# A change to a kernel

A Trainium2 kernel in Tile. Each change is traced through the code before it is run; then its result is given, and at the end why.

## The inputs

From the reference program:

~~~python
D_MODEL = 1024
BATCH = 1
SEQ = 1024
DEPTH = 2
N_EVEN = (DEPTH + 1) // 2
N_ODD = DEPTH // 2
LRU_WIDTH = D_MODEL // 2
LRU_HEADS = 8
LRU_HEAD_DIM = LRU_WIDTH // LRU_HEADS
LRU_CONV = 4
LRU_C = 8.0
LRU_MIN_RAD = 0.9
LRU_MAX_RAD = 0.999
SC_WIDTH = D_MODEL // 2
SC_CONV = 3
EVEN_IN = 2 * LRU_WIDTH + 3 * SC_WIDTH
SGU_WIDTH = D_MODEL // 2
SGU_HEADS = 8
SGU_HEAD_DIM = SGU_WIDTH // SGU_HEADS
CHUNK = 128
FOX_HEADS = 8
FOX_HEAD_DIM = 64
FOX_WIDTH = FOX_HEADS * FOX_HEAD_DIM
Q_BLOCK = 128
ODD_IN = 2 * SGU_WIDTH + 3 * FOX_WIDTH + FOX_HEADS
D_FF = 2816
FFN_CONV = 3
EPS = 1e-6
kernel_name = "hybrid_rglru_shortconv_sgu_fox_block"
_drawn_inputs = setup_inputs
def setup_inputs(seed: int = 0) -> dict:
    key = jax.random.key(seed)
    ks = jax.random.split(key, 32)
    f32 = jnp.float32
    def dense(k, shape, fan_in):
        return jax.random.normal(k, shape, f32) * fan_in ** -0.5
    def gain(k, shape):
        return 1.0 + 0.05 * jax.random.normal(k, shape, f32)
    def bias(k, shape):
        return 0.1 * jax.random.normal(k, shape, f32)
    a_c = jax.random.uniform(ks[9], (N_EVEN, LRU_WIDTH), f32, LRU_MIN_RAD, LRU_MAX_RAD)
    s_base = a_c ** (1.0 / LRU_C)
    lru_lambda = jnp.log(s_base) - jnp.log1p(-s_base)
    return {
        "x": jax.random.normal(ks[0], (BATCH, SEQ, D_MODEL), f32),
        "mix0_norm": gain(ks[1], (N_EVEN, D_MODEL)),
        "mix0_w_in": dense(ks[2], (N_EVEN, D_MODEL, EVEN_IN), D_MODEL),
        "lru_conv_w": dense(ks[3], (N_EVEN, LRU_CONV, LRU_WIDTH), LRU_CONV),
        "lru_conv_b": bias(ks[4], (N_EVEN, LRU_WIDTH)),
        "lru_wa": dense(ks[5], (N_EVEN, LRU_HEADS, LRU_HEAD_DIM, LRU_HEAD_DIM), LRU_HEAD_DIM),
        "lru_ba": bias(ks[6], (N_EVEN, LRU_WIDTH)),
        "lru_wx": dense(ks[7], (N_EVEN, LRU_HEADS, LRU_HEAD_DIM, LRU_HEAD_DIM), LRU_HEAD_DIM),
        "lru_bx": bias(ks[8], (N_EVEN, LRU_WIDTH)),
        "lru_lambda": lru_lambda,
        "sconv_w": dense(ks[10], (N_EVEN, SC_CONV, SC_WIDTH), SC_CONV),
        "sconv_b": bias(ks[11], (N_EVEN, SC_WIDTH)),
        "mix0_w_out": dense(ks[12], (N_EVEN, LRU_WIDTH + SC_WIDTH, D_MODEL), LRU_WIDTH + SC_WIDTH),
        "mix1_norm": gain(ks[13], (N_ODD, D_MODEL)),
        "mix1_w_in": dense(ks[14], (N_ODD, D_MODEL, ODD_IN), D_MODEL),
        "sgu_norm": gain(ks[15], (N_ODD, SGU_WIDTH)),
        "sgu_w": dense(ks[16], (N_ODD, SGU_HEADS, CHUNK, CHUNK), CHUNK),
        "sgu_b": 1.0 + bias(ks[17], (N_ODD, SGU_HEADS, CHUNK)),
        "fox_bf": bias(ks[18], (N_ODD, FOX_HEADS)),
        "mix1_w_out": dense(ks[19], (N_ODD, SGU_WIDTH + FOX_WIDTH, D_MODEL), SGU_WIDTH + FOX_WIDTH),
        "ffn_norm": gain(ks[20], (DEPTH, D_MODEL)),
        "ffn_up": dense(ks[21], (DEPTH, D_MODEL, 2 * D_FF), D_MODEL),
        "ffn_conv_w": dense(ks[22], (DEPTH, FFN_CONV, 2 * D_FF), FFN_CONV),
        "ffn_conv_b": bias(ks[23], (DEPTH, 2 * D_FF)),
        "ffn_down": dense(ks[24], (DEPTH, D_FF, D_MODEL), D_FF),
        "final_norm": gain(ks[25], (D_MODEL,)),
    }
def setup_inputs(seed=0):
    import zlib
    import numpy as np
    out = dict(_drawn_inputs(seed))
    spreads = {}
    factors = {'lru_ba': 6.802, 'lru_bx': 4.326, 'sgu_norm': 5.299, 'fox_bf': 4.769}
    for name, (base, spread) in spreads.items():
        noise = np.random.default_rng([zlib.crc32(name.encode()), seed]).standard_normal(out[name].shape)
        drawn = base * np.exp(spread * noise) if base else spread * noise
        out[name] = __import__('jax').numpy.asarray(drawn.astype(out[name].dtype))
    for name, factor in factors.items():
        out[name] = (out[name] * factor).astype(out[name].dtype)
    return out
~~~

## The kernel

This version passes the check below. Parts that the changes do not touch are left out, as marked.

~~~python
from contextlib import ExitStack, nullcontext
import concourse.bass as bass
import concourse.tile as tile
from concourse import mybir
from concourse.masks import make_identity
from concourse._compat import with_exitstack
F32 = mybir.dt.float32
F32R = mybir.dt.float32r
AF = mybir.ActivationFunctionType
ALU = mybir.AluOpType
AX = mybir.AxisListType
PSUM = bass.MemoryType.PSUM
DRAM = bass.MemoryType.DRAM
P = 128
T = 1024
H = 512
D = 1024
DC = 8
NH = 8
HD = 64
DFF = 2816
NF = DFF // P
EPS = 1e-6
LEAD = 16
TICK = 5
BANKS = {"S": 2, "pf": 3, "pt": 2, "acc": 1}
LAG = 2
EARLY = 3
NTH = 3
NWST = 2
MARKS = [LEAD, 49, 84, 122, 163, 200, 243, 263, 300]
LRU_C = 8.0
GROUPS = {0: [(0, 8), (8, 6), (14, 8)], 1: [(0, 8), (8, 6), (14, 4), (18, 4)]}
HALF = (slice(0, H), slice(H, T))
START = [(a[0], int(a[1])) for a in "r0 r1 s0 r2 s1 p0 r3 s2 p1 s3 p2 w0 p3".split()]
A_STEPS = ((), (0,), (1,), (2,), (3,), (4,), (5,), (6, 7))
def run(*gens):
    for g in gens:
        for _ in g:
            pass
def weave(main, fill, pace, done=0, stop=None):
    for pos in main:
        want = pace(pos)
        while done < want and fill is not None:
            if next(fill, "end") == "end":
                fill = None
            done += 1
        if stop is not None and pos >= stop:
            break
    if fill is not None:
        run(fill)
class Weights:
    def __init__(self, nc, pool, plan):
        self.nc, self.pool, self.plan = nc, pool, plan
        self.eng = nc.vector
        self.more = None
        self.raw, self.ready = [], {}
        self.n_dma = self.n_conv = self.n_get = self.n_take = 0
        self.n_ring = 0
    def _dma(self):
        n = NWST + (self.more is not None)
        while self.n_dma < min(self.n_conv + n, len(self.plan)):
            key, ap = self.plan[self.n_dma]
            k, m = ap.shape[1], ap.shape[2]
            if self.more is not None and self.n_dma % 3 == 2:
                w = self.more.tile([P, DC, P], F32, tag="wst2", name=f"wst{self.n_dma}")
            else:
                w = self.pool.tile([P, DC, P], F32, tag="wst", bufs=NWST, name=f"wst{self.n_dma}")
            self.nc.sync.dma_start(w[:, :k, :m], ap)
            self.raw.append((w, k, m))
            self.n_dma += 1
    def pair(self):
        n = self.n_ring
        self.n_ring += 1
        if self.more is not None and n % 5 > 2:
            return [self.more.tile([P, DC, P], F32R, tag=t, bufs=2, name=f"{t}x{n}")
                    for t in ("wh2", "wl2")]
        return [self.pool.tile([P, DC, P], F32R, tag=t, bufs=3, name=f"{t}{n}")
                for t in ("wh", "wl")]
    def ahead(self, depth=3, eng=None):
        self._dma()
        while self.n_conv < min(self.n_get + depth, len(self.plan)):
# ... lines 83 to 85 left out
            wh, wl = self.pair()
            self.nc.scalar.copy(wh[:, :k, :m], w[:, :k, :m])
            (eng or self.eng).tensor_tensor(
                wl[:, :k, :m], w[:, :k, :m], wh[:, :k, :m].bitcast(F32), op=ALU.subtract)
# ... lines 90 to 93 left out
    def get(self, key, depth=3):
        assert self.plan[self.n_get][0] == key, (self.plan[self.n_get][0], key)
        self.ahead(depth)
        r = self.ready.pop(self.n_get)
        self.n_get += 1
        return r
    def take(self, key):
        assert self.plan[self.n_take][0] == key + "*", (self.plan[self.n_take][0], key)
        self._dma()
        self.n_take += 1
        return self.raw[self.n_take - 1][0]
    def done(self):
        self.n_conv += 1
        self.n_get += 1
        self._dma()
@with_exitstack
def trunk(ctx: ExitStack, tc: tile.TileContext, x, mix0_norm, mix0_w_in, lru_conv_w, lru_conv_b,
# ... lines 111 to 117 left out
    def win(w, c0):
        return w[0, :, c0:c0 + P].rearrange("(k p) m -> p k m", p=P)
# ... lines 120 to 133 left out
        def dn(h, f0, n):
            for oc in range(DC):
                plan.append((f"{ly}d{h}{f0}{oc}",
                             ffn_down[ly, f0 * P:(f0 + n) * P, oc * P:(oc + 1) * P]
                             .rearrange("(k p) m -> p k m", p=P)))
# ... lines 139 to 151 left out
        def p_sgu(c):
            plan.append((f"1g{c}", win(mix1_w_in, 512 + c * P)))
            plan.append((f"1u{c}", win(mix1_w_in, c * P)))
        def p_qkv(c):
            for i, nm in enumerate("qkv"):
                plan.append((f"1{nm}{c}", win(mix1_w_in, 1024 + 512 * i + c * P)))
# ... lines 158 to 167 left out
    cp = ctx.enter_context(tc.tile_pool(name="const", bufs=1))
    wpool = ctx.enter_context(tc.tile_pool(name="wp", bufs=1))
    tmp = ctx.enter_context(tc.tile_pool(name="tmp", bufs=1))
    dram = ctx.enter_context(tc.tile_pool(name="dr", bufs=1, space=DRAM))
    W = Weights(nc, wpool, plan)
    def t4(name):
        return tmp.tile([P, T], F32, tag="t4", bufs=4, name=name)
    def t2(name):
        return tmp.tile([P, H], F32, tag="t2", bufs=4, name=name)
    def pbig(name):
        return psum["big"].tile([P, T], F32, tag="big", name=name)
    psum = {}
    def open_psum(name):
        psum["one"] = None
        psum["cms"] = [tc.tile_pool(name=f"{t}{name}", bufs=n, space=PSUM)
                       for t, n in (("big", 2), ("sml", 4))]
        psum["big"], psum["sml"] = [cm.__enter__() for cm in psum["cms"]]
    def close_psum():
        for cm in psum["cms"][::-1]:
            cm.__exit__(None, None, None)
    open_psum("a")
    def psml(name):
        if psum["one"]:
            return psum["one"](name)
        return psum["sml"].tile([P, H], F32, tag="sml", name=name)
    eps = cp.tile([P, 1], F32, name="eps")
    dve.memset(eps, EPS)
    junk = cp.tile([P, 1], F32, name="junk")
    act.activation(junk, eps, AF.Abs_reciprocal_sqrt)
    ident = cp.tile([P, P], F32, name="ident")
    make_identity(nc, ident)
    ones = cp.tile([P, P], F32, name="ones")
    pool.memset(ones, 1.0 / D)
    def load_rows(name, groups):
        n = sum(r for _, r in groups)
        raw = t2(f"raw_{name}")[:, :P]
        at, offs = 0, []
        for ap, r in groups:
            nc.sync.dma_start(raw[at:at + r, :], ap)
            offs.append(at)
            at += r
        t = cp.tile([P, n], F32, name=f"par_{name}")
        return t, offs, raw, n
    def turn_rows(t, offs, raw, n):
        ps = psml("pt")
        pe.transpose(ps[:, :n], raw[:n, :], ident[:n, :n])
        dve.tensor_copy(t, ps[:, :n])
        return t
    def r1(ap):
        return ap.rearrange("a (c p) -> (a c) p", p=P)
    AH = cp.tile([P, DC, T], F32R, name="AH")
    AL = cp.tile([P, DC, T], F32R, name="AL")
    st = {"hT": None, "pool": None}
    def open_h(name):
        st["pool"] = tc.tile_pool(name=f"h_{name}", bufs=1, side="right")
        p = st["pool"].__enter__()
        st["hT"] = p.tile([P, DC, T], F32, name=f"hT_{name}")
    def close_h():
        st["pool"].__exit__(None, None, None)
        st["hT"] = None
    hdr = dram.tile([P, DC, T], F32, name="hdr")
    class Norm:
        def __init__(self, half, gcol, name, put=False):
            self.h, self.gcol, self.name = half, gcol, f"{name}{half}"
            self.put = put
            self.hT = st["hT"]
            self.ss = None
        def sq(self, c):
            s = HALF[self.h]
            t = self.ss = (t2(f"ss_{self.name}") if c == 0 else self.ss)
            if c == 0:
                act.activation(t, self.hT[:, c, s], AF.Square)
            else:
                q = t2(f"sq_{self.name}{c}")
                act.activation(q, self.hT[:, c, s], AF.Square)
                dve.tensor_tensor(t, t, q, op=ALU.add)
        def rstd(self):
            ps = psml(f"ms_{self.name}")
            pe.matmul(ps, ones, self.ss, start=True, stop=True)
            r0, q = t2(f"r0_{self.name}"), t2(f"q_{self.name}")
            act.activation(r0, ps, AF.Abs_reciprocal_sqrt, bias=eps)
            dve.scalar_tensor_tensor(q, ps, EPS, r0, op0=ALU.add, op1=ALU.mult)
            dve.scalar_tensor_tensor(q, q, -0.5, r0, op0=ALU.mult, op1=ALU.mult)
            dve.scalar_tensor_tensor(r0, q, 1.5, r0, op0=ALU.add, op1=ALU.mult)
            self.r = r0
        def chunk(self, c, eng=None):
            s = HALF[self.h]
            y = self.hT[:, c, s] if self.put else t2(f"y_{self.name}{c}")
            dve.scalar_tensor_tensor(y, self.hT[:, c, s], self.gcol(c), self.r,
                                     op0=ALU.mult, op1=ALU.mult)
            split(AH[:, c, s], AL[:, c, s], y, eng or (pool if c % 2 else dve))
        def rest(self):
            self.rstd()
            for c in range(DC):
                self.chunk(c, dve)
    def rsqrt_set():
        act.activation(junk, eps, AF.Abs_reciprocal_sqrt)
    def split(h, l, src, eng=None):
        return (act.copy(h, src),
                (eng or dve).tensor_tensor(l, src, h.bitcast(F32), op=ALU.subtract))
    def proj_half(ps, w, s, hook=None):
        wh, wl = w
        for k in range(DC):
            for i, (a, b) in enumerate(((wh, AH), (wh, AL), (wl, AH))):
                pe.matmul(ps, a[:, k], b[:, k, s], start=(k == 0 and i == 0),
                          stop=(k == DC - 1 and i == 2))
            if k == 3 and hook is not None:
                hook()
    def proj(key):
        w = W.get(key)
        ps = pbig(key)
        for s in HALF:
            proj_half(ps[:, s], w, s)
        return ps
    def proj_two(k1, k2, hook=None, between=None):
        w1, w2 = W.get(k1), W.get(k2)
        p1, p2 = pbig(k1), pbig(k2)
        for h, s in enumerate(HALF):
            for p_, w in ((p1, w1), (p2, w2)):
                proj_half(p_[:, s], w, s, hook)
                hook = None
            if h == 0 and between is not None:
                between()
        return p1, p2
    def conv(dst, src, taps, bias):
        n = len(taps)
        act.activation(dst, src, AF.Identity, scale=taps[n - 1], bias=bias)
        for j in range(n - 2, -1, -1):
            dl = n - 1 - j
            dve.scalar_tensor_tensor(dst[:, dl:], src[:, :T - dl], taps[j], dst[:, dl:],
                                     op0=ALU.mult, op1=ALU.add)
    def cols(t, off, n=1):
        return lambda c: t[:, off + c:off + c + 1]
    order = [s for s in ("mix0", "ffn0", "mix1", "ffn1") if s in stages] + ["fin"]
    sp_cm = tc.tile_pool(name="start", bufs=1)
    spl = sp_cm.__enter__()
    g0 = spl.tile([P, D], F32, name="g0")
    xs_, last = [], {}
    class Start:
        def __init__(self, half):
            self.h = half
            self.ss = spl.tile([P, 4, 4], F32, name=f"sss{half}")
        def load(self, tt):
            xt = spl.tile([P, D], F32, tag="x", bufs=5, name=f"x{tt}")
            nc.sync.dma_start(xt, x[tt * P:(tt + 1) * P, :])
            xs_.append(xt)
        def root(self, tt):
            y = t4(f"xn{tt}")
            sm = self.ss[:, tt % 4]
            v, r, q = sm[:, 1:2], sm[:, 2:3], sm[:, 3:4]
            act.activation(y, xs_[tt], AF.Square, accum_out=sm[:, 0:1])
            dve.tensor_scalar(v, sm[:, 0:1], 1.0 / D, EPS, op0=ALU.mult, op1=ALU.add)
            act.activation(r, v, AF.Abs_reciprocal_sqrt)
            dve.tensor_tensor(q, v, r, op=ALU.mult)
            dve.scalar_tensor_tensor(q, q, -0.5, r, op0=ALU.mult, op1=ALU.mult)
            dve.scalar_tensor_tensor(r, q, 1.5, r, op0=ALU.add, op1=ALU.mult)
            return y, r
        def scale(self, tt, y, r):
            dve.scalar_tensor_tensor(y, xs_[tt], r, g0, op0=ALU.mult, op1=ALU.mult)
        def put(self, tt, y):
            for q_ in range(2):
                ps = psml(f"xp{tt}{q_}")
                for i in range(4):
                    c = 4 * q_ + i
                    pe.transpose(ps[:, i * P:(i + 1) * P], y[:, c * P:(c + 1) * P], ident)
                src = ps.rearrange("p (i t) -> p i t", i=4)
                dst = slice(4 * q_, 4 * q_ + 4), slice(tt * P, (tt + 1) * P)
                last["act"] = act.copy(AH[:, dst[0], dst[1]], src)
                last["dve"] = dve.tensor_tensor(
                    AL[:, dst[0], dst[1]], src, AH[:, dst[0], dst[1]].bitcast(F32),
                    op=ALU.subtract)
        def rest(self):
            t0 = 4 * self.h
            if self.h == 0:
                warm = psml("warm")
                for _ in range(12):
                    pe.matmul(warm[:, :P], ident, ident, start=True, stop=True)
            ys = {}
            for op, i in START:
                if op == "r":
                    ys[i] = self.root(t0 + i)
                elif op == "s":
                    self.scale(t0 + i, *ys[i])
                elif op == "p":
                    self.put(t0 + i, ys[i][0])
                elif self.h == 0:
                    W.ahead(1, pool)
            if self.h == 1:
                turn_rows(*par_rows)
                sp_cm.__exit__(None, None, None)
    norm = [Start(0), Start(1)]
    for tt in range(4):
        norm[0].load(tt)
        if tt == 0:
            nc.sync.dma_start(g0, mix0_norm.partition_broadcast(P))
    W._dma()
    par_rows = load_rows("a", [
        (r1(mix0_norm), 8), (lru_conv_w[0].rearrange("k (c p) -> (k c) p", p=P), 16),
        (r1(lru_conv_b), 4), (r1(lru_ba), 4), (r1(lru_bx), 4), (r1(lru_lambda), 4),
        (sconv_w[0].rearrange("k (c p) -> (k c) p", p=P), 12), (r1(sconv_b), 4),
        (r1(mix1_norm), 8), (r1(ffn_norm), 16),
        (final_norm.rearrange("(c p) -> c p", p=P), 8), (sgu_b[0], 8)])
    par, o = par_rows[:2]
    (o_n0, o_lw, o_lb, o_ba, o_bx, o_lam, o_sw, o_sb, o_n1, o_fn, o_fin, o_gb) = o
    gcols = {"mix0": cols(par, o_n0), "mix1": cols(par, o_n1), "ffn0": cols(par, o_fn),
             "ffn1": cols(par, o_fn + 8), "fin": cols(par, o_fin)}
    for tt in range(4, 8):
        norm[0].load(tt)
    norm[0].rest()
    class Out:
        def __init__(self, ly):
            self.ly = ly
            open_h(f"o{ly}")
            self.hT = st["hT"]
            if ly:
                for s in HALF:
                    for c in range(DC):
                        nc.sync.dma_start(self.hT[:, c, s], hdr[:, c, s])
            g = gcols[order[order.index(f"mix{ly}") + 1]]
            self.norms = [Norm(h, g, f"no{ly}", put=True) for h in range(2)]
        def residual(self, oc):
            xc = t4(f"xc{oc}").rearrange("p (n c) -> p n c", n=DC)
            nc.sync.dma_start(xc, x[:, oc * P:(oc + 1) * P].rearrange("(n p) c -> p n c", p=P))
            for h in range(2):
                ps = psml(f"xr{oc}{h}")
                for i in range(4):
                    pe.transpose(ps[:, i * P:(i + 1) * P], xc[:, 4 * h + i], ident)
                act.copy(self.hT[:, oc, HALF[h]], ps)
        def evict(self, ps, h, oc):
            s, hT = HALF[h], self.hT
            if h == 1 and oc == 0:
                self.norms[0].rstd()
            dve.tensor_tensor(hT[:, oc, s], ps, hT[:, oc, s], op=ALU.add)
            nc.sync.dma_start(hdr[:, oc, s], hT[:, oc, s])
            self.norms[h].sq(oc)
            for c in A_STEPS[oc] if h else ():
                self.norms[0].chunk(c)
        def block(self, h, oc):
            ps = psml(f"op{self.ly}{h}{oc}")
            proj_half(ps, W.get(f"{self.ly}o{h}{oc}"), HALF[h])
            return ps
    def out_proj0(y_rest):
        o_ = Out(0)
        turn_cw = load_cw(0)
        o_.residual(0)
        for oc in range(DC):
            w = W.get(f"0o0{oc}")
            if oc < DC - 1:
                o_.residual(oc + 1)
            ps = psml(f"op00{oc}")
            proj_half(ps, w, HALF[0])
            if oc == 0:
                y_rest()
                rsqrt_set()
            if oc == 3:
                turn_cw()
            o_.evict(ps, 0, oc)
        for oc in range(DC):
            o_.evict(o_.block(1, oc), 1, oc)
        return o_.norms
    cw = {}
    def load_cw(ly):
        w = [ffn_conv_w[ly, k].rearrange("(c p) -> c p", p=P) for k in range(3)]
        b = ffn_conv_b[ly].rearrange("(c p) -> c p", p=P)
        rows = (load_rows(f"c{ly}0", [(w[0], 44), (w[1], 44)]),
                load_rows(f"c{ly}1", [(w[2], 44), (b, 44)]))
        def turn():
            cw[ly] = [turn_rows(*r) for r in rows]
        return turn
    hid = [dram.tile([P, NF, T], F32, name=f"hid{i}") for i in range(2)]
    def ffn(ly, norms):
        after = order[order.index(f"ffn{ly}") + 1]
        taps = [cols(cw[ly][0], 0), cols(cw[ly][0], 44), cols(cw[ly][1], 0)]
        bias = cols(cw[ly][1], 44)
        fp = tc.tile_pool(name=f"ffn{ly}", bufs=1)
        pl = fp.__enter__()
        TH = pl.tile([P, 3, 4, H], F32R, name=f"TH{ly}")
        TL = pl.tile([P, 3, 4, H], F32R, name=f"TL{ly}")
        fd_cm = tc.tile_pool(name=f"fd{ly}", bufs=1)
        fd = fd_cm.__enter__()
        A0, A1 = HALF
        Y = {"11": [t[:, 0:4, A0] for t in (AH, AL)], "21": [t[:, 4:8, A0] for t in (AH, AL)],
             "22": [t[:, 4:8, A1] for t in (AH, AL)], "1": [t[:, 0:4, A1] for t in (AH, AL)],
             "2": [t[:, 0] for t in (TH, TL)], "3": [t[:, 1] for t in (TH, TL)],
             "4": [t[:, 2] for t in (TH, TL)]}
        w2 = [None]
        ws = {}
        def prep_a(f):
            w = ws[f] = {"g": W.take(f"{ly}g{f}"), "v": W.take(f"{ly}v{f}"), "a": W.pair()}
            split(*w["a"], w["g"])
        def prep_s(f, n):
            w = ws[f]
            g, v = w["g"], w["v"]
            if n == 0:
                s1 = w["s1"] = (t2(f"s1{ly}{f}") if w2[0] is None else
                                w2[0].tile([P, H], F32, tag="s1", bufs=2, name=f"s1{ly}{f}")
                                ).rearrange("p (k m) -> p k m", k=4)
                dve.tensor_tensor(s1, v[:, 0:4], v[:, 4:8], op=ALU.add)
                dve.tensor_tensor(v[:, 0:4], g[:, 0:4], v[:, 0:4], op=ALU.subtract)
            else:
                dve.tensor_tensor(g[:, 0:4], w["s1"], g[:, 0:4], op=ALU.subtract)
                dve.tensor_tensor(g[:, 4:8], g[:, 4:8], g[:, 0:4], op=ALU.subtract)
        def prep_b(f):
            w = ws[f]
            w["b"] = W.pair()
            low = split(*w["b"], w["g"])[1]
            W.done()
            return low
        def prep_c(f):
            w = ws[f]
            w["c"] = W.pair()
            split(*w["c"], w["v"])
            W.done()
        def prep_d(f):
            w = ws[f]
            w["d"] = [fd.tile([P, 4, P], F32R, tag=t, name=f"{t}{ly}{f}") for t in ("dh", "dl")]
            split(*w["d"], w["s1"])
        def prod(ps, x, k0, y, first=True):
            (xh, xl), (yh, yl) = x, Y[y]
            for k in range(4):
                for i, (a, b) in enumerate(((xh, yh), (xh, yl), (xl, yh))):
                    last = pe.matmul(ps, a[:, k0 + k], b[:, k],
                                     start=(first and k == 0 and i == 0),
                                     stop=(k == 3 and i == 2), skip_group_check=True)
            return last
        def t4x(name):
            return w2[0].tile([P, T], F32, tag="t4x", bufs=2, name=name)
        class Tail:
            def __init__(self, f, g, v):
                self.f, self.g, self.v = f, g, v
            def ident(self):
                f, new = self.f, t4x if w2[0] is not None else t4
                self.cg, self.cv = new(f"cg{ly}{f}"), new(f"cv{ly}{f}")
                act.activation(self.cg, self.g, AF.Identity, scale=taps[2](f), bias=bias(f))
                act.activation(self.cv, self.v, AF.Identity, scale=taps[2](NF + f),
                               bias=bias(NF + f))
            def tap(self, dst, src, c, j):
                dl = 2 - j
                dve.scalar_tensor_tensor(dst[:, dl:], src[:, :T - dl], taps[j](c), dst[:, dl:],
                                         op0=ALU.mult, op1=ALU.add)
            def conv_g(self):
                for j in (1, 0):
                    self.tap(self.cg, self.g, self.f, j)
            def silu(self):
                act.activation(self.cg, self.cg, AF.Silu)
            def conv_v(self, j):
                self.tap(self.cv, self.v, NF + self.f, j)
            def end(self):
                dve.tensor_tensor(self.cv, self.cv, self.cg, op=ALU.mult)
                nc.sync.dma_start(hid[ly][:, self.f], self.cv)
            def rest(self):
                self.conv_g()
                self.silu()
                self.conv_v(1)
                self.conv_v(0)
                self.end()
            def whole(self):
                self.ident()
                self.rest()
        p0 = proj_two(f"{ly}g0", f"{ly}v0", norms[1].rest)
        prep_a(1)
        prep_s(1, 0)
        prep_s(1, 1)
        y11, y21, y12, y22 = (st["hT"][:, a, s] for s in HALF
                              for a in (slice(0, 4), slice(4, 8)))
        tt2 = [t4(f"T2{i}{ly}").rearrange("p (k t) -> p k t", k=2) for i in range(2)]
        ks = slice(0, 2), slice(2, 4)
        dve.tensor_tensor(y11, y12, y11, op=ALU.subtract)
        for k, t in zip(ks, tt2):
            dve.tensor_tensor(t, y22[:, k], y11[:, k], op=ALU.subtract)
            t2h, t2l = split(TH[:, 0, k], TL[:, 0, k], t)
        prep_b(1)
        first = [t4(f"{n}0{ly}") for n in "gv"]
        act.copy(first[0], p0[0])
        prep_d(1)
        def tokens(p1):
            with tc.issue_after(t2h.ins), tc.issue_after(t2l.ins):
                _, t1l = split(*Y["1"], y11)
                dve.tensor_tensor(y12[:, ks[0]], y22[:, ks[0]], y12[:, ks[0]], op=ALU.subtract)
            with tc.issue_after(p1.ins), tc.issue_after(t1l.ins):
                dve.tensor_tensor(y12[:, ks[1]], y22[:, ks[1]], y12[:, ks[1]], op=ALU.subtract)
                split(TH[:, 1, ks[0]], TL[:, 1, ks[0]], y12[:, ks[0]])
                prep_c(1)
                split(TH[:, 1, ks[1]], TL[:, 1, ks[1]], y12[:, ks[1]])
                act.copy(first[1], p0[1])
                for k, t in zip(ks, tt2):
                    dve.tensor_tensor(y21[:, k], y21[:, k], t, op=ALU.subtract)
                    _, t4l = split(TH[:, 2, k], TL[:, 2, k], y21[:, k])
            close_h()
            w2_cm = tc.tile_pool(name=f"w2{ly}", bufs=1)
            W.more = w2[0] = w2_cm.__enter__()
            return w2_cm, t4l
        prev = Tail(0, *first)
        slots = [(AH[:, c], AL[:, c]) for c in range(DC)]
        th6, tl6 = (t.rearrange("p a b t -> p (a b t)").rearrange("p (s t) -> p s t", t=T)
                    for t in (TH, TL))
        slots += [(th6[:, c], tl6[:, c]) for c in range(6)]
        def stage(f, slot):
            r = t4(f"hr{ly}{f}")
            nc.sync.dma_start(r, hid[ly][:, f])
            split(*slots[slot], r)
        w = ws[1]
        X, R, YZ = psml(f"X{ly}1"), psml(f"R{ly}1"), pbig(f"YZ{ly}1")
        y_, z_ = YZ[:, HALF[0]], YZ[:, HALF[1]]
        g, v = t4(f"g{ly}1"), t4(f"v{ly}1")
        prod(X, w["a"], 0, "11")
        p1 = t2(f"p1{ly}1")
        w2_cm, t4l = tokens(act.copy(p1, X))
        with tc.issue_after(t4l.ins):
            prep_a(2)
        prod(y_, w["a"], 4, "21")
        dve.tensor_tensor(g[:, HALF[0]], y_, p1, op=ALU.add)
        prod(R, w["b"], 4, "22")
        prod(X, w["b"], 0, "2", False)
        u2 = t2(f"u2{ly}1")
        act.copy(u2, X)
        m5 = prod(z_, w["d"], 0, "1")
        prep_s(2, 0)
        with tc.issue_after(m5.ins):
            prod(X, w["c"], 0, "3", False)
        u3 = t2(f"u3{ly}1")
        act.copy(u3, X)
        prep_s(2, 1)
        prep_d(2)
        dve.tensor_tensor(v[:, HALF[1]], z_, u3, op=ALU.add)
        dve.tensor_tensor(u2, z_, u2, op=ALU.add)
        dve.tensor_tensor(g[:, HALF[1]], R, u2, op=ALU.add)
        b2l = prep_b(2)
        p4 = prod(X, w["c"], 4, "4", False)
        act.copy(v[:, HALF[0]], X)
        with tc.issue_after(b2l.ins):
            prep_c(2)
            prev.whole()
        prev = Tail(1, g, v)
        prev.ident()
        for f in range(2, NF):
            w, nxt = ws.pop(f), f + 1 if f + 1 < NF else None
            X = psml(f"X{ly}{f}")
            YZ = pbig(f"YZ{ly}{f}")
            y_, z_ = YZ[:, HALF[0]], YZ[:, HALF[1]]
            g, v = t4(f"g{ly}{f}"), t4(f"v{ly}{f}")
            with tc.issue_after(p4.ins) if f == 2 else nullcontext():
                prod(X, w["a"], 0, "11")
            p1 = t2(f"p1{ly}{f}")
            act.copy(p1, X)
            if nxt:
                prep_a(nxt)
            prev.conv_g()
            prod(y_, w["a"], 4, "21")
            prev.silu()
            dve.tensor_tensor(g[:, HALF[0]], y_, p1, op=ALU.add)
            prev.conv_v(1)
            prod(X, w["b"], 0, "2", False)
            u2 = t2(f"u2{ly}{f}")
            act.copy(u2, X)
            prev.conv_v(0)
            prev.end()
            prod(z_, w["d"], 0, "1")
            p5 = t2(f"p5{ly}{f}")
            act.copy(p5, z_)
            if nxt:
                prep_s(nxt, 0)
            prod(X, w["c"], 0, "3", False)
            u3 = t2(f"u3{ly}{f}")
            act.copy(u3, X)
            if nxt:
                prep_s(nxt, 1)
                prep_d(nxt)
            else:
                for c in range(4):
                    stage(c, c)
            dve.tensor_tensor(v[:, HALF[1]], p5, u3, op=ALU.add)
            prod(z_, w["b"], 4, "22", False)
            dve.tensor_tensor(g[:, HALF[1]], z_, u2, op=ALU.add)
            if nxt:
                prep_b(nxt)
            prod(X, w["c"], 4, "4", False)
            act.copy(v[:, HALF[0]], X)
            if nxt:
                prep_c(nxt)
            prev = Tail(f, g, v)
            prev.ident()
        W.ahead(2)
        for c in range(4, 8):
            stage(c, c)
        prev.rest()
        W.more = w2[0] = None
        w2_cm.__exit__(None, None, None)
        fd_cm.__exit__(None, None, None)
        open_h(f"f{ly}")
        hT = st["hT"]
        for c in range(DC):
            nc.sync.dma_start(hT[:, c], hdr[:, c])
        def down(h, tag, f0, a, oc):
            wh, wl = W.get(f"{ly}d{tag}{f0}{oc}")
            for s in (HALF if h is None else (HALF[h],)):
                ps = psml(f"dp{ly}{f0}{oc}{s.start}")
                n = len(a)
                for k in range(n):
                    ah, al = a[k]
                    for i, (p_, q_) in enumerate(((wh, ah), (wh, al), (wl, ah))):
                        pe.matmul(ps, p_[:, k], q_[:, s], start=(k == 0 and i == 0),
                                  stop=(k == n - 1 and i == 2))
                dve.tensor_tensor(hT[:, oc, s], ps, hT[:, oc, s], op=ALU.add)
        def finish(f0, a):
            n = len(a)
            ws = [[t.rearrange("p k m -> p (k m)") for t in W.get(f"{ly}t{f}")]
                  for f in range(f0, NF - 1)]
            raw = t4("wlast")
            nc.sync.dma_start(raw, ffn_down[ly, (NF - 1) * P:NF * P, :])
            split(*slots[8], raw)
            ws.append(slots[8])
            fin_cm = tc.tile_pool(name="fin", bufs=1)
            pl = fin_cm.__enter__()
            gf = pl.tile([P, D], F32, name="gf")
            nc.sync.dma_start(gf, final_norm.rearrange("(a d) -> a d", a=1).partition_broadcast(P))
            rsqrt_set()
            def residual(tt):
                r = t4(f"res{tt}")
                for q in range(2):
                    ps = psml(f"rt{tt}{q}")
                    for i in range(4):
                        pe.transpose(ps[:, i * P:(i + 1) * P],
                                     hT[:, 4 * q + i, tt * P:(tt + 1) * P], ident)
                    act.copy(r[:, HALF[q]], ps)
                return r
            def part(ps, tt, k0, k1):
                ts_ = slice(tt * P, (tt + 1) * P)
                for s in HALF:
                    for k in range(k0, k1):
                        (ah, al), (wh, wl) = a[k], ws[k]
                        for i, (p_, q_) in enumerate(((ah, wh), (al, wh), (ah, wl))):
                            pe.matmul(ps[:, s], p_[:, ts_], q_[:, s], start=(k == 0 and i == 0),
                                      stop=(k == n - 1 and i == 2), skip_group_check=True)
            def out_tile(tt, ps, r):
                o_ = t4(f"o{tt}")
                sm = pl.tile([P, 4], F32, tag="fsm", bufs=3, name=f"fsm{tt}")
                ss, v, rt, q = (sm[:, i:i + 1] for i in range(4))
                dve.tensor_tensor(r, ps, r, op=ALU.add)
                act.activation(o_, r, AF.Square, accum_out=ss)
                dve.tensor_scalar(v, ss, 1.0 / D, EPS, op0=ALU.mult, op1=ALU.add)
                act.activation(rt, v, AF.Abs_reciprocal_sqrt)
                dve.tensor_tensor(q, v, rt, op=ALU.mult)
                dve.scalar_tensor_tensor(q, q, -0.5, rt, op0=ALU.mult, op1=ALU.mult)
                dve.scalar_tensor_tensor(rt, q, 1.5, rt, op0=ALU.add, op1=ALU.mult)
                for s in HALF:
                    dve.scalar_tensor_tensor(o_[:, s], r[:, s], rt, gf[:, s],
                                             op0=ALU.mult, op1=ALU.mult)
                    nc.sync.dma_start(out[tt * P:(tt + 1) * P, s], o_[:, s])
            res = [residual(0), residual(1)]
            ps = [pbig("f0"), pbig("f1")]
            for tt in range(2):
                part(ps[tt], tt, 0, n - 1)
            for tt in range(DC):
                if tt >= 2:
                    ps.append(pbig(f"f{tt}"))
                    part(ps[tt], tt, 0, n - 1)
                part(ps[tt], tt, n - 1, n)
                out_tile(tt, ps[tt], res[tt])
                if tt + 2 < DC:
                    res.append(residual(tt + 2))
            fin_cm.__exit__(None, None, None)
        new = None
        plans = {0: (slots[0:8], [(8 + i, 8 + i) for i in range(6)]),
                 8: (slots[8:14], [(14 + i, i) for i in range(8)]),
                 14: (slots[0:8] if ly == 0 else slots[0:4], []),
                 18: (slots[4:8], [])}
        for f0, n in GROUPS[ly]:
            a, todo = plans[f0]
            if f0 + n < NF:
                for oc in range(DC):
                    down(None, "x", f0, a, oc)
                    for f, c in todo[oc:oc + 1]:
                        stage(f, c)
            elif ly:
                finish(f0, a)
            else:
                new = [Norm(0, gcols[after], f"nf{ly}"), Norm(1, gcols[after], f"nf{ly}")]
                rsqrt_set()
                for h in range(2):
                    for oc in range(DC):
                        down(h, str(h), f0, a, oc)
                        if after.startswith("mix"):
                            nc.sync.dma_start(hdr[:, oc, HALF[h]], hT[:, oc, HALF[h]])
                        if h == 1 and oc == 0:
                            new[0].rstd()
                            W.eng = pool
                        new[h].sq(oc)
                        for c in A_STEPS[oc] if h else ():
                            new[0].chunk(c)
        W.eng = dve
        fp.__exit__(None, None, None)
        return new
    def mix0(norms):
        pxa, pga = proj_two("0xa0", "0ga0", between=norms[1].rest)
        yp = tc.tile_pool(name="y0", bufs=1)
        ypl = yp.__enter__()
        Y = ypl.tile([P, DC, T], F32, name="Y0")
        lp = tc.tile_pool(name="l0", bufs=1)
        pl = lp.__enter__()
        small = pl.tile([P, 40], F32, name="lsm")
        lam = par[:, o_lam:o_lam + 4]
        al_, th, e, s_, s2, acc, sp4 = (small[:, 4 * i:4 * i + 4] for i in range(7))
        act.activation(al_, lam, AF.Abs)
        act.activation(th, al_, AF.Tanh, scale=1.0 / 32)
        dve.tensor_scalar(e, th, 1.0, None, op0=ALU.add)
        dve.reciprocal(e, e)
        dve.tensor_scalar(th, th, -1.0, 1.0, op0=ALU.mult, op1=ALU.add)
        dve.tensor_tensor(e, e, th, op=ALU.mult)
        for _ in range(4):
            dve.tensor_tensor(e, e, e, op=ALU.mult)
        dve.tensor_scalar(s_, e, 2.0, None, op0=ALU.add)
# ... lines 780 to 791 left out
        for nm, wsrc in (("a", lru_wa), ("x", lru_wx)):
# ... lines 793 to 798 left out
            h_ = pl.tile([P, 4, P], F32R, name=f"gwh{nm}")
            l_ = pl.tile([P, 4, P], F32R, name=f"gwl{nm}")
            with tc.issue_after(last["act"].ins), tc.issue_after(last["dve"].ins):
                split(h_, l_, raw)
            gw.append((h_, l_))
        def lt(name, bufs=1, dt=F32):
            return pl.tile([P, T], dt, tag=name[:-1], bufs=bufs, name=name)
        def gate(name, w, c, xh, xl):
            out_ = []
            for hh, s in enumerate(HALF):
                ps = psml(f"{name}{hh}")
                for i, (a, b) in enumerate(((w[0], xh), (w[0], xl), (w[1], xh))):
                    pe.matmul(ps, a[:, c], b[:, s], start=i == 0, stop=i == 2)
                out_.append((ps, s))
            return out_
# ... lines 814 to 817 left out
        def y_put(c, h):
            split(AH[:, c, HALF[h]], AL[:, c, HALF[h]], Y[:, c, HALF[h]])
        for c in range(4):
# ... lines 821 to 831 left out
            cpr = t4(f"cpr{c}")
            act.copy(cpr, pcp)
            pra = gate(f"ra{c}", gw[0], c, xh, xl)
            pix = gate(f"ix{c}", gw[1], c, xh, xl)
# ... lines 836 to 865 left out
        lp.__exit__(None, None, None)
        r = out_proj0(lambda: [y_put(c, 1) for c in range(DC)])
        yp.__exit__(None, None, None)
        return r
    def mix1(norms):
        close_h()
        close_psum()
        ps_cm = tc.tile_pool(name="ps1", bufs=1, space=PSUM)
        psp = ps_cm.__enter__()
        keep_cm, rest_cm = (tc.tile_pool(name=n, bufs=1) for n in ("l1k", "l1r"))
        keep, rest = keep_cm.__enter__(), rest_cm.__enter__()
        lo, hi = slice(0, HD), slice(HD, P)
        def bank(tag, name):
            return psp.tile([P, H], F32, tag=tag, bufs=BANKS[tag], name=name)
        def pfill(name):
            return bank("pf", name)
        def ptask(name):
            return bank("pf", name)
        psum["one"] = pfill
        pend = []
        def after(n, fn):
            pend.append([n, fn])
        def tick():
            due = []
            for t in pend:
                t[0] -= 1
                if t[0] == 0:
                    due.append(t)
            for t in due:
                pend.remove(t)
                t[1]()
# ... lines 897 to 912 left out
        fraw = rest.tile([P, DC, NH], F32, name="fraw")
        pool.dma_start(fraw, mix1_w_in[0, :, 2560:2568].rearrange("(k p) m -> p k m", p=P))
        fst = rest.tile([P, DC, 16], F32R, name="fst")
        split(fst[:, :, 0:8], fst[:, :, 8:16], fraw)
        bf = rest.tile([8, 1], F32, name="bf")
        pool.dma_start(bf, fox_bf.rearrange("a h -> h a"))
        sel = rest.tile([16, 8], F32, name="sel")
        dve.tensor_tensor(sel, ident[0:16, 0:8], ident[0:16, 8:16], op=ALU.add)
        cdr = dram.tile([NH, T], F32, name="cdr")
        ydr = dram.tile([P, DC, T], F32, name="ydr")
# ... lines 923 to 925 left out
        def f_half(hh):
            pf = pfill(f"f{hh}")
            for k in range(DC):
                for i, b in enumerate((AH, AL)):
                    pe.matmul(pf[0:16], fst[:, k], b[:, k, HALF[hh]], start=(k == 0 and i == 0),
                              stop=(k == DC - 1 and i == 1))
            rows = t2(f"frow{hh}")
            act.copy(rows[0:16], pf[0:16])
            f_rows.append(rows)
        def f_end():
            for hh, s in enumerate(HALF):
                pg = bank("acc", f"fl{hh}")
                pe.matmul(pg[0:8], sel, f_rows[hh][0:16], start=True, stop=True)
                dve.tensor_scalar(lx[0:8, s], pg[0:8], bf, None, op0=ALU.add)
            act.activation(cr[0:8], lx[0:8], AF.Abs)
            act.activation(cr[0:8], cr[0:8], AF.Sigmoid)
            act.activation(cr[0:8], cr[0:8], AF.Ln)
            dve.scalar_tensor_tensor(lx[0:8], lx[0:8], 0.0, cr[0:8], op0=ALU.min, op1=ALU.add)
            dve.tensor_tensor_scan(cr[0:8], on8[0:8], lx[0:8], 0.0, op0=ALU.mult, op1=ALU.add)
            nc.sync.dma_start(cdr, cr[0:8])
        stk, cbs = {}, {}
        def load_c(h_):
            cbs[h_] = (keep if h_ % 2 else rest).tile([P, T], F32, tag="cb", name=f"cb{h_}")
            nc.sync.dma_start(cbs[h_], cdr[h_:h_ + 1, :].partition_broadcast(P))
        def qkv(pr, first=False):
            e, o_ = 2 * pr, 2 * pr + 1
            sides = ((e, lo, hi), (o_, hi, lo))
            def stack(tag, h_, shape):
                if (tag, h_) not in stk:
                    p_, n_ = (keep, 1) if h_ % 4 == 3 else (rest, 3 if tag == "qs" else 2)
                    stk[tag, h_] = p_.tile(shape, F32R, tag=tag, bufs=n_, name=f"{tag}{h_}")
                return stk[tag, h_]
            def tail_q(ps, s, hh):
                for h_, r, nr in sides:
                    q = stack("qs", h_, [P, T])
                    act.activation(q[r, s], ps[r], AF.Copy, scale=-(HD ** -0.5))
                    dve.scalar_tensor_tensor(q[nr, s], ps[r], -(HD ** -0.5),
                                             q[r, s].bitcast(F32), op0=ALU.mult, op1=ALU.subtract)
            def tail_k(ps, s, hh):
                for h_, r, nr in sides:
                    k_, l_ = stack("kh", h_, [P, T]), stack("kl", h_, [P, T])
                    act.copy(k_[r, s], ps[r])
                    dve.tensor_tensor(l_[r, s], ps[r], k_[r, s].bitcast(F32), op=ALU.subtract)
                    pool.tensor_copy(k_[nr, s], k_[r, s].bitcast(F32))
                    nc.sync.dma_start(l_[nr, s].bitcast(F32), l_[r, s].bitcast(F32))
            def tail_v(ps, s, hh):
                v = t2(f"v{pr}{hh}")
                act.copy(v, ps)
                def turn():
                    pt = ptask(f"vt{pr}{hh}")
                    for i in range(4):
                        pe.transpose(pt[:, i * P:(i + 1) * P], v[:, i * P:(i + 1) * P], ident)
                    pv = pt.rearrange("p (n c) -> p n c", n=4)
                    for h_, r, _ in sides:
                        vv = stack("vv", h_, [P, DC, P])[:, 4 * hh:4 * hh + 4]
                        act.copy(vv[:, :, lo], pv[:, :, r])
                        dve.tensor_tensor(vv[:, :, hi], pv[:, :, r], vv[:, :, lo].bitcast(F32),
                                          op=ALU.subtract)
                after(1, turn)
            tails = {"q": tail_q, "k": tail_k, "v": tail_v}
            if first:
                ws = {nm: W.get(f"1{nm}{pr}") for nm in "qkv"}
                for nm in "qkv":
                    yield from half(f"1{nm}{pr}", ws[nm], 0, tails[nm],
                                    norms[1].rest if nm == "q" else None)
                for nm in "qkv":
                    yield from half(f"1{nm}{pr}", ws[nm], 1, tails[nm])
# ... lines 993 to 1003 left out
        def attn(h_):
# ... lines 1005 to 1009 left out
            def soft(j):
                n = (j + 1) * P
                q_ = slice(j * P, n)
                S = []
# ... lines 1014 to 1019 left out
                cm = keep.tile([P, P], F32, tag="cm", bufs=2, name=f"cm{h_}{j}")
                pool.affine_select(cm, cb[:, q_], [[-1, P]], ALU.is_ge, 1e30, base=0,
                                   channel_multiplier=1)
                sm = keep.tile([P, 8], F32, tag="sm", bufs=4, name=f"sm{h_}{j}")
# ... lines 1024 to 1037 left out
            def pv(g):
                j0, j1 = pts[2 * g], pts[2 * g + 1]
                acc = []
                def mm(m, th, tl):
                    if not acc:
                        acc.append(bank("acc", f"acc{h_}{g}"))
                    for i in range(2):
                        kb = 2 * m + i
                        c0 = P if kb == 2 * g + 1 else 0
                        for z, t in enumerate((th, tl)):
                            pe.matmul(acc[0][:, c0:256], stk["vv", h_][:, kb],
                                      t[:, 256 * i:256 * i + 256 - c0],
                                      start=(kb == 0 and z == 0),
                                      stop=(kb == 2 * g + 1 and z == 1), skip_group_check=True)
                todo = []
                for m in range(g + 1):
# ... lines 1054 to 1060 left out
                    th = keep.tile([P, H], F32R, tag="th", bufs=NTH, name=f"th{h_}{g}{m}")
                    tl = keep.tile([P, H], F32R, tag="tl", bufs=NTH, name=f"tl{h_}{g}{m}")
                    act.copy(th[:, :a], pt[:, :a])
                    dve.tensor_tensor(tl[:, :a], pt[:, :a], th[:, :a].bitcast(F32),
                                      op=ALU.subtract)
                    todo.append((m, th, tl))
                    if len(todo) == LAG:
                        mm(*todo.pop(0))
                    yield
                while todo:
                    mm(*todo.pop(0))
                    if todo:
                        yield
                yt = keep.tile([P, 256], F32, tag="yt", bufs=2, name=f"yt{h_}{g}")
                act.copy(yt[lo], acc[0][hi, :256])
                if h_ == NH - 1:
                    at = rows, 7, slice(256 * g, 256 * g + 256)
# ... lines 1078 to 1084 left out
        def chain(heads):
            prev = None
            for h_ in heads:
                soft, pv = attn(h_)
                n = 0
                for step in steps(soft, pv, prev, h_):
                    n += 1
                    yield h_ + min(n / 22, 0.999)
                prev = pv
            for _ in prev(3):
                n += 1
                yield h_ + min(n / 22, 0.999)
# ... lines 1097 to 1111 left out
        mhalf = rest.tile([P, 8], F32, name="mhalf")
        pool.memset(mhalf, -0.5)
        def sgu(c):
            raw = t2(f"sw{c}")[:, :256].rearrange("p (e s) -> p e s", e=2)
            nc.sync.dma_start(raw, sgu_w[0, 2 * c:2 * c + 2].rearrange("e t s -> t e s"))
            gain = rest.tile([P, P], F32, tag="gain", name=f"gain{c}")
# ... lines 1118 to 1120 left out
            wth = rest.tile([P, 2, P], F32R, tag="wth", name=f"wth{c}")
            wtl = rest.tile([P, 2, P], F32R, tag="wtl", name=f"wtl{c}")
            us = []
            def turn_w():
                pw = ptask(f"pw{c}")
                for e in range(2):
                    pe.transpose(pw[:, e * P:(e + 1) * P], raw[:, e], ident)
                pw_ = pw[:, :256].rearrange("p (e s) -> p e s", e=2)
                split(wth, wtl, pw_)
            def tail_g(ps, s, hh):
                gz = t2(f"gz{c}{hh}")
                act.activation(gz, ps, AF.Gelu_apprx_tanh)
                after(1, lambda: norm_g(gz, s, hh))
            def norm_g(gz, s, hh):
                pt = ptask(f"gt{c}{hh}")
# ... lines 1136 to 1139 left out
                sm = rest.tile([P, 4, 8], F32, tag="gsm", bufs=2, name=f"gsm{c}{hh}")
# ... lines 1141 to 1152 left out
                gvh = rest.tile([P, H], F32R, tag="gvh", name=f"gvh{c}{hh}")
                gvl = rest.tile([P, H], F32R, tag="gvl", name=f"gvl{c}{hh}")
                split(gvh, gvl, sq)
                after(1, lambda: mix(hh, gvh, gvl, g3))
            def mix(hh, gvh, gvl, sg):
                gh, gl = (t.rearrange("p (n d) -> p n d", n=4) for t in (gvh, gvl))
                pm = ptask(f"pm{c}{hh}").rearrange("p (e n d) -> p e n d", e=2, n=4)
                for e in range(2):
                    d_ = slice(e * HD, (e + 1) * HD)
                    for i, (a, b) in enumerate(((wth, gh), (wth, gl), (wtl, gh))):
                        pe.matmul(pm[:, e], a[:, e], b[:, :, d_], start=i == 0, stop=i == 2)
                    act.activation(sg[:, :, d_], pm[:, e], AF.Identity,
                                   bias=par[:, o_gb + 2 * c + e:o_gb + 2 * c + e + 1])
                after(1, lambda: gate(hh, sg))
            def tail_u(ps, s, hh):
                u = t2(f"u{c}{hh}")
                act.activation(u, ps, AF.Gelu_apprx_tanh)
                us.append(u)
            def gate(hh, sg):
                pt = ptask(f"mt{c}{hh}")
                for i in range(4):
                    pe.transpose(pt[:, i * P:(i + 1) * P], sg[:, i], ident)
                dve.tensor_tensor(us[hh], pt, us[hh], op=ALU.mult)
                if c == 3:
                    split(AH[:, 3, HALF[hh]], AL[:, 3, HALF[hh]], us[hh])
                else:
                    nc.sync.dma_start(ydr[:, c, HALF[hh]], us[hh])
# ... lines 1180 to 1184 left out
        def fill():
            for pr in range(4):
                yield from sgu(pr)
                if pr < 3:
                    yield from qkv(pr + 1)
            while pend:
                tick()
                yield
        run(qkv(0, first=True))
        filler = fill()
        for _ in range(LEAD):
            next(filler)
        heads = chain(range(NH))
        weave(heads, filler,
              lambda pos: MARKS[int(pos)] + (pos % 1) * (MARKS[int(pos) + 1] - MARKS[int(pos)]),
              LEAD, stop=7 + 13 / 22)
        rest_cm.__exit__(None, None, None)
        def y_half(h):
            s = HALF[h]
            for c in (0, 1, 2, 4, 5, 6, 7):
                r = lo if c == 7 else slice(0, P)
                y = t2(f"yr{h}{c}")
                nc.sync.dma_start(y[r], ydr[r, c, s])
                split(AH[r, c, s], AL[r, c, s], y[r])
        y_half(0)
        o_ = Out(1)
        def part(ps, w, ks):
            for k in ks:
                for i, (a, b) in enumerate(((w[0], AH), (w[0], AL), (w[1], AH))):
                    pe.matmul(ps, a[:, k], b[:, k, HALF[0]], start=(k == 0 and i == 0),
                              stop=(k == DC - 1 and i == 2))
                yield
        def blocks():
# ... lines 1218 to 1223 left out
            for oc in range(EARLY):
                ps, w = early.pop(0)
                yield from part(ps, w, (DC - 1,))
                o_.evict(ps, 0, oc)
# ... lines 1228 to 1232 left out
        def share(pos):
            n_[0] += 1
            return 2.4 * n_[0]
# ... lines 1236 to 1241 left out
        for oc in range(DC):
# ... lines 1243 to 1245 left out
            o_.evict(ps, 1, oc)
        return o_.norms
    for s_ in order[:-1]:
        if s_ == "mix0":
# ... lines 1250 to 1256 left out
_INS = ['x', 'mix0_norm', 'mix0_w_in', 'lru_conv_w', 'lru_conv_b', 'lru_wa', 'lru_ba', 'lru_wx',
# ... lines 1258 to 1260 left out
_OUTS = [((1, 1024, 1024), 'float32')]
def kernel(**inputs):
# ... lines 1263 to 1269 left out
    for name in _INS:
        a = _np.ascontiguousarray(inputs[name])
        arrays[f"in_{name}_dram"] = a
        args.append(nc.dram_tensor(f"in_{name}_dram", a.shape, _mybir.dt.from_np(a.dtype), kind="ExternalInput").ap())
    for i, (shape, dtype) in enumerate(_OUTS):
        dt = _mybir.dt.from_np(_np.dtype(dtype))
        args.append(nc.dram_tensor(f"out_{i}_dram", shape, dt, kind="ExternalOutput").ap())
    with _tile.TileContext(nc) as tc:
        trunk(tc, *args)
    r = _run(nc, [arrays], core_ids=[0])
# ... lines 1280 to 1282 left out
~~~

## The check

Each version is built for the chip and then run in the instruction-level simulator with its race detector on. The run must end, and the outputs must be finite and agree with the reference within bounds. A version can fail by a data race, a semaphore race, a deadlock, NaN or inf, wrong values, a read of memory that it has not written, or a refusal by the build. The simulator fills memory that was never written with NaN and refuses most reads of bytes that still belong to an earlier tile. Tile gives a tile its slot at its first write; tiles of one tag take their slots in the order in which the code first writes them, while other ready work may be reordered; a deadlock over slots is found when the kernel is built.

## Change 1, to the kernel above

~~~diff
--- before.py
+++ after.py
@@ -540,7 +540,7 @@
         first = [t4(f"{n}0{ly}") for n in "gv"]
         act.copy(first[0], p0[0])
         prep_d(1)
-        def tokens(p1):
+        def tokens(p1, add_g):
             with tc.issue_after(t2h.ins), tc.issue_after(t2l.ins):
                 _, t1l = split(*Y["1"], y11)
                 dve.tensor_tensor(y12[:, ks[0]], y22[:, ks[0]], y12[:, ks[0]], op=ALU.subtract)
@@ -550,6 +550,8 @@
                 prep_c(1)
                 split(TH[:, 1, ks[1]], TL[:, 1, ks[1]], y12[:, ks[1]])
                 act.copy(first[1], p0[1])
+                after_g = add_g()
+            with tc.issue_after(after_g.ins):
                 for k, t in zip(ks, tt2):
                     dve.tensor_tensor(y21[:, k], y21[:, k], t, op=ALU.subtract)
                     _, t4l = split(TH[:, 2, k], TL[:, 2, k], y21[:, k])
@@ -567,16 +569,16 @@
             nc.sync.dma_start(r, hid[ly][:, f])
             split(*slots[slot], r)
         w = ws[1]
-        X, R, YZ = psml(f"X{ly}1"), psml(f"R{ly}1"), pbig(f"YZ{ly}1")
-        y_, z_ = YZ[:, HALF[0]], YZ[:, HALF[1]]
+        X, R = psml(f"X{ly}1"), psml(f"R{ly}1")
+        y_, z_ = pbig(f"Y{ly}1")[:, HALF[0]], pbig(f"Z{ly}1")[:, HALF[1]]
         g, v = t4(f"g{ly}1"), t4(f"v{ly}1")
         prod(X, w["a"], 0, "11")
         p1 = t2(f"p1{ly}1")
-        w2_cm, t4l = tokens(act.copy(p1, X))
+        copied = act.copy(p1, X)
+        prod(y_, w["a"], 4, "21")
+        w2_cm, t4l = tokens(copied, lambda: dve.tensor_tensor(g[:, HALF[0]], y_, p1, op=ALU.add))
         with tc.issue_after(t4l.ins):
             prep_a(2)
-        prod(y_, w["a"], 4, "21")
-        dve.tensor_tensor(g[:, HALF[0]], y_, p1, op=ALU.add)
         prod(R, w["b"], 4, "22")
         prod(X, w["b"], 0, "2", False)
         u2 = t2(f"u2{ly}1")
~~~

### Trace

1. The diff, in order.
 - Hunk 1: `tokens` gains the parameter `add_g`. No buffer changes.
 - Hunk 2: after `act.copy(first[1], p0[1])`, `after_g = add_g()` runs inside the block that is after `p1` and `t1l`. The loop over `zip(ks, tt2)` moves into a new block, `tc.issue_after(after_g.ins)`. This touches `y21`, the `T2` tiles (tag `t4`), `TH[:, 2]` and `TL[:, 2]`.
 - Hunk 3: the single `YZ` tile (tag `big`) becomes two `big` tiles, `Y` and `Z`, each used in one half. The `"21"` product moves before `tokens`. The add into `g[:, HALF[0]]` (tag `t4`) moves into `tokens` as the lambda.

2. PSUM: does the pool hold two more `big` tiles? `open_psum` gives `("big", 2)` and `("sml", 4)`. A `[P, T]` F32 tile is 4096 bytes, two banks, so the pools take 4 + 4 = 8 banks, with no growth. `proj_two` holds both `big` slots as `p0[0]` and `p0[1]`.
 `Y1` is first written by `prod(y_, w["a"], 4, "21")`. It can take the slot of `p0[0]`, whose last reader `act.copy(first[0], p0[0])` precedes it. `Z1` is first written by `m5`, after `tokens`. Its slot comes from `p0[1]`, whose last reader `act.copy(first[1], p0[1])` is inside `tokens`, or from `Y1` once the add has read it. No wait there points forward.

3. Are the halves `Y[:, HALF[0]]` and `Z[:, HALF[1]]` written before they are read? `y_` is 512 fp32 columns, one bank, filled by the four-k product with `start` at its first matmul; `add_g` reads exactly that. `z_` is filled by `prod(z_, w["d"], 0, "1")` and read by the `v` and `u2` adds. The unused halves are never read. The Trainium skill's PSUM page limits one matmul output to one 2 KiB bank, and both halves obey it.

4. Does the moved `"21"` product read overwritten data? `Y["21"]` is `AH[:, 4:8, A0]` and `AL[:, 4:8, A0]`. Inside `tokens`, `Y["1"]` splits into `AH[:, 0:4, A1]`, a different region, and `prep_c` writes a new pair. `w["a"]` was made by `prep_a(1)`. Nothing conflicts.

5. The operands of `add_g`: `y_` in PSUM, `p1` in SBUF, output `g` in SBUF, on VectorE. One PSUM input is legal. The lambda closes over `g`, `y_` and `p1`, all bound before the call, and it returns the instruction, so `.ins` exists as it does for `t2h`.

6. Where does `g` get its memory? `t4` is `tag="t4", bufs=4`. The `t4` tiles of this prologue up to `g`, by first write, are:
 - `T20` and `T21`, written by the subtractions into `t`;
 - `first[0]`, written by `act.copy(first[0], p0[0])`;
 - `first[1]`, written by `act.copy(first[1], p0[1])` inside `tokens`;
 - `g`, now written by `add_g`, the fifth.

7. Which of the four can be free at `add_g`? `first[0]` and `first[1]` are held by `prev = Tail(0, *first)` and read by `prev.whole()`, which comes after `prep_c(2)`, far later. `T20` is read last by `dve.tensor_tensor(y21[:, k], y21[:, k], t, ...)` at k = 0:2, and `T21` by the same line at k = 2:4. Both reads stand in the loop after `after_g = add_g()`. All four slots are thus occupied when `g` asks for one. In the old order the add came after the whole loop, so `T20` was already released.

8. Could the scheduler run the loop's subtraction first and free `T20`? The subtraction is on VectorE, and it is traced inside `tc.issue_after(after_g.ins)`, which adds an edge from it to the add on the same engine. It must therefore come after `add_g`. The add needs a `t4` slot, the first one releasable is `T20`'s, and that release depends on the subtraction. `T21` gives the same circle. The `first` tiles do not break it: `prev.whole()` is behind `b2l`, and `prep_b(2)` depends on `prep_a(2)`, whose subtraction is behind `t4l`, which is again behind the add.

9. The first pass through `ffn(0)` already meets this, since `tt2`, `first` and `g` do not depend on `ly`. The remaining space check is moot, as no pool grows.

10. Ranking: the PSUM split, the moved product and the operands close. The circle of step 8 holds on every schedule, between the slot for `g` and the reads of `T20` and `T21`. The forecast is a deadlock over `t4` slots, found while the kernel is built.

Verdict before the run: it deadlocks (chance of passing: 3 in 100).

### Result

The version deadlocked.

~~~text
DeadlockException: Deadlock detected!
Tile g01_2646 (needed by I-2689, InstTensorTensor from kernel.py::579) is waiting for a slot of tag 't4' of pool 'tmp' (bufs=4); all of that tag's slots are held by T200_2620, T210_2621, g00_2635, v00_2636.
Tile wst42_2700 (needed by I-2701, InstDMACopy from kernel.py::69) is waiting for a slot of tag 'wst' of pool 'wp' (bufs=2); all of that tag's slots are held by wst40_2633, wst41_2684.
Tile YZ02_2811 (needed by I-2834, InstMatmult from kernel.py::489) is waiting for a slot of tag 'big' of pool 'biga' (bufs=2); all of that tag's slots are held by Y01_2644, Z01_2645.
If the tiles on a line above must be live at the same time, raise bufs= for their tag or give some of them another tag.
  line 1279, in kernel: with _tile.TileContext(nc) as tc:
~~~

## Trying a fix

Steps 6 to 8 found it: `g01` waits at the add while `T200`, `T210`, `g00` and `v00` hold the `t4` slots, and `issue_after(after_g.ins)` holds back the `T200` release. One `y21` subtraction must precede `add_g`. The `wst42` and `YZ02` lines follow from that stall.

~~~diff
--- before.py
+++ after.py
@@ -551,9 +551,10 @@
                 split(TH[:, 1, ks[1]], TL[:, 1, ks[1]], y12[:, ks[1]])
                 act.copy(first[1], p0[1])
+                dve.tensor_tensor(y21[:, ks[0]], y21[:, ks[0]], tt2[0], op=ALU.subtract)
                 after_g = add_g()
             with tc.issue_after(after_g.ins):
-                for k, t in zip(ks, tt2):
-                    dve.tensor_tensor(y21[:, k], y21[:, k], t, op=ALU.subtract)
-                    _, t4l = split(TH[:, 2, k], TL[:, 2, k], y21[:, k])
+                split(TH[:, 2, ks[0]], TL[:, 2, ks[0]], y21[:, ks[0]])
+                dve.tensor_tensor(y21[:, ks[1]], y21[:, ks[1]], tt2[1], op=ALU.subtract)
+                _, t4l = split(TH[:, 2, ks[1]], TL[:, 2, ks[1]], y21[:, ks[1]])
             close_h()
             w2_cm = tc.tile_pool(name=f"w2{ly}", bufs=1)
~~~

The first `y21` subtraction is the last read of `T20` and no longer waits for the add, so `g` gets that slot. `T21` is freed later, before `v` is first written. Every operand and product stays the same, and no pool grows. The `Y` and `Z` tiles still fit the two `big` slots, since the two copies into `first` free `p0`. A hidden second circle in the PSUM or `w2` order is the remaining risk. Chance of passing: 88 in 100.

The patched version passed the check.

The run confirms that one subtraction ahead of `add_g` opens the circle; the patched version was not run on a chip. The patch cures the fault. It keeps the earlier product, the `Y` and `Z` split and the block behind the add, but gives up the add's place ahead of the first `y21` subtraction. Calling `add_g` after both subtractions, still inside `tokens`, is another place to mend.

## Why change 1 failed

A tile gets its slot at its first write, so that write must not be ordered ahead of the reads that free the slot it needs. The slot rule comes from the check's description and the code's `bufs=4`. In the version before the change the add stood after `tokens`, with no edge from it to the subtractions, so they could release a `T2` slot first.

On a chip. The build stops while the instructions are being ordered, so no program exists and nothing reaches a chip.

The trace in hindsight. Steps 6 to 8 decided it, and they hold. The message also bears on step 2: `big` is held by Y01 and Z01, so both `p0` tiles had been released and the split of `YZ` was not the obstacle. The first run did not test steps 3 and 4, on the halves and the moved reads, because the build stopped. The patched version keeps those lines and passed, which agrees with them. No deciding step rested on left-out lines.

To carry over. When a tile's first write is moved earlier and other work is ordered behind it, count the live tiles of its tag at that point and check that the slot it needs is not freed only by the work placed behind it.
